# A change to a kernel

A Trainium2 kernel in Tile. Each change is traced through the code before it is run; then its result is given, and at the end why.

## The inputs

From the reference program:

~~~python
D_MODEL = 1024
BATCH = 1
SEQ = 512
DEPTH = 2
HEAD_DIM = 64
N_SB_HEADS = 4
N_MOBA_HEADS = 4
N_MLA_HEADS = 4
N_NSA_HEADS = 4
N_MEM_HEADS = 4
MEM_LEN = 256
BRANCH_W = 4 * HEAD_DIM
N_BRANCHES = 5
Q_BLOCK = 128
MOBA_BLOCK = 256
MOBA_TOPK = 3
MLA_Q_RANK = 256
MLA_KV_RANK = 128
MLA_NOPE = 64
MLA_ROPE = 32
MLA_V = 64
ROPE_THETA = 10000.0
NSA_CMP_LEN = 32
NSA_CMP_STRIDE = 16
NSA_SEL_LEN = 64
NSA_TOPN = 16
NSA_WINDOW = 512
NSA_PHI_HIDDEN = 128
N_GROUPS = 4
EXPERTS_PER_GROUP = 4
N_EXPERTS = N_GROUPS * EXPERTS_PER_GROUP
D_EXPERT = 256
TOPK_IN_GROUP = 2
DEEPNORM_ALPHA = (2.0 * DEPTH) ** 0.25
DEEPNORM_BETA = (8.0 * DEPTH) ** -0.25
LN_EPS = 1e-5
RMS_EPS = 1e-6
NEG = -1e30
BIG = 1e30
IN_TOTAL = sum(IN_SIZES)
IN_SPLITS = tuple(int(c) for c in np.cumsum(IN_SIZES)[:-1])
kernel_name = 'hybrid_gated_sparse_mixers_hmoe'
~~~

The reference program's inputs, by name, type and shape:

~~~text
x: float32 [1, 512, 1024]
mem: float32 [1, 256, 1024]
w_in: float32 [2, 1024, 2860]
g_cq: float32 [2, 256]
g_ckv: float32 [2, 128]
w_uq: float32 [2, 256, 384]
w_ukv: float32 [2, 128, 512]
nsa_pe: float32 [2, 32, 64]
w_phi_k1: float32 [2, 2048, 128]
w_phi_k2: float32 [2, 128, 64]
w_phi_v1: float32 [2, 2048, 128]
w_phi_v2: float32 [2, 128, 64]
w_mem_kv: float32 [2, 1024, 512]
w_br: float32 [2, 5, 256, 1024]
w_gate: float32 [2, 5, 1024, 1024]
b_gate: float32 [2, 5, 1024]
w_out: float32 [2, 1024, 1024]
ln1_g: float32 [2, 1024]
ln1_b: float32 [2, 1024]
w_rg: float32 [2, 1024, 4]
b_rg: float32 [2, 4]
w_re: float32 [2, 4, 1024, 4]
b_re: float32 [2, 4, 4]
w_up: float32 [2, 16, 1024, 512]
w_down: float32 [2, 16, 256, 1024]
ln2_g: float32 [2, 1024]
ln2_b: float32 [2, 1024]
~~~

## The kernel

This version passes the check below. Parts that the changes do not touch are left out, as marked.

~~~python
import math
from contextlib import ExitStack
import numpy as np
import concourse.bass as bass
import concourse.tile as tile
from concourse import mybir
F32 = mybir.dt.float32
F32R = mybir.dt.float32r
BF16 = mybir.dt.bfloat16
I32 = mybir.dt.int32
U32 = mybir.dt.uint32
AF = mybir.ActivationFunctionType
ALU = mybir.AluOpType
AX = mybir.AxisListType
P = 128
D = 1024
S = 512
# ... lines 18 to 26 left out
CAP = 112
NE = 16
DE = 256
SLOPES = [2.0 ** (-2.0 * (h + 1)) for h in range(4)]
def host_constants():
# ... lines 32 to 40 left out
        cs[:, i, :NCMP] = np.where(d >= 0, d, BIGN)
    c["cstrip"] = cs
    half = 16
    freqs = np.power(np.float32(10000.0), -np.arange(half, dtype=np.float32) / np.float32(half)).astype(np.float32)
    ang = np.arange(S, dtype=np.float32)[None, :] * freqs[:, None]
    cos, sin = np.cos(ang).astype(np.float32), np.sin(ang).astype(np.float32)
    r = np.concatenate([cos, cos, -sin, sin], 0)
    c["rope"] = np.concatenate([r, r], 0)
    m = np.zeros((P, 2, P), np.float32)
    m[:, 0] = np.eye(P)
    m[:, 1] = np.triu(np.ones((P, P)), 1)
    q = np.arange(P)
    c["mask"] = np.where(np.arange(P + 1)[None, :] <= q[:, None], 0.0, -1e30).astype(np.float32)
    c["mats"] = m
    v = np.zeros((P, 48), np.float32)
    v[:, 0] = q >= 31
    v[:, 32:48] = np.arange(16, 0, -1) / 64.0
    v[:, 8:24] = float(CAP) * np.arange(16)
    v[:, 24:28] = SLOPES
    c["vec"] = v
    c["iota"] = np.tile(np.arange(CAP, dtype=np.float32), (P, 1))
    return c
class Trunk:
    def __init__(self, tc, A, C, out, dbg=None, upto=None):
# ... lines 65 to 71 stand in the diff
    def dump(self, name, ap):
        if name in self.dbg:
            self.nc.sync.dma_start(self.dbg[name], ap)
    def sb(self, pool, shape, tag, dt=F32):
        return pool.tile(shape, dt, tag=tag, name=self.nm(tag))
    def ps(self, tag, shape=(P, 512)):
        return self.pp[tag].tile(list(shape), F32, tag=tag, name=self.nm(tag))
    def hi(self, out, in_, scale=None, eng="act"):
        nc = self.nc
        if eng == "act":
            if scale is None:
                return nc.scalar.copy(out, in_)
            elif isinstance(scale, float):
                return nc.scalar.activation(out, in_, AF.Copy, scale=scale)
            else:
                return nc.scalar.activation(out, in_, AF.Copy, scale=scale)
        else:
            if scale is None:
                return nc.vector.tensor_copy(out, in_)
            else:
                return nc.vector.tensor_scalar(out, in_, scale, None, ALU.mult)
    def lo(self, out, in_, hi, scale=None, eng="dve"):
        nc = self.nc
        e = nc.vector if eng == "dve" else nc.gpsimd
        if scale is None:
# ... lines 97 to 119 stand in the diff
        self.mm(out, al, bh, False, stop)
    def tr(self, out, in_, k=P):
        return self.nc.tensor.transpose(out, in_, self.ident[:k, :k])
    def load_w(self, src, shape, tag="rw", pool=None):
        t = self.sb(pool or self.wp, [P, 1024 if tag == "rw" else 256], tag)
        n = 1
        for x in shape:
            n *= x
        v = t[:, :n]
        if len(shape) == 2:
            v = v.rearrange("p (a b) -> p a b", a=shape[0])
        if src is not None:
            self.loaded = self.nc.sync.dma_start(v, src)
        return v
    def after(self, i):
        return self.tc.issue_after(i.ins) if i else ExitStack()
    def split_w(self, raw, tag="wh", eng="dve", pool=None, after=(None, None)):
        a, b = raw.shape[1:]
        n = a * b if tag == "bh" else 1024
        t = self.sb(pool or self.wp, [P, 2, n], tag, F32R)
        h, l = (t[:, i, : a * b].rearrange("p (a b) -> p a b", a=a) for i in range(2))
        with self.after(after[0]):
            self.hi(h, raw)
        with self.after(after[1]):
# ... lines 144 to 147 left out
    def fm_tile(self, wh, wl, M=P, N=S, x=None, cut=1):
        o = self.ps("f")
        xh, xl = (self.xh, self.xl) if x is None else x
        for c in range(cut):
            n = slice(c * N // cut, (c + 1) * N // cut)
            for k in range(KT):
                for m, (a, b) in enumerate(((wh, xh), (wh, xl), (wl, xh))):
                    self.mm(o[:M, n], a[:, k, :M], b[:, k, n], c + k + m == 0, k == KT - 1 and m == 2, skip_group_check=cut > 1)
        return o
    def fm_chunk(self, w, c0, use, n=2, cut=1):
        for j in range(n):
            h, l = self.split_w(self.load_w(self.cols(w, c0 + j * P, P), (KT, P)))
            use(j, self.fm_tile(h, l, cut=cut))
            yield
    def tm_chunk(self, w, c0, use, x=None, nt=NT, outer="k"):
        xh, xl = (self.xh, self.xl) if x is None else x
        o = [self.ps("f") for _ in range(nt // 2)]
        hl = {}
        def part(g, kk, t):
# ... lines 167 to 172 left out
            for m, (a, b) in enumerate(((xh, h), (xh, l), (xl, h))):
                self.mm(d, a[:, k, sl], b[:, kk, :], k == 0 and m == 0 and t % 2 == 0, k == KT - 1 and m == 2, skip_group_check=True)
# ... lines 175 to 179 left out
        for t in range(nt):
# ... lines 181 to 183 left out
            use(t, o[t // 2][:, 256 * (t % 2) : 256 * (t % 2) + 256])
            yield
    H2 = (slice(0, 64), slice(64, 128))
    def q_stack(self, ps, rows, scale):
        q = self.sb(self.ap, [P, S], "qk", F32R)
        other = self.H2[rows.start == 0]
# ... lines 190 to 192 left out
    def k_pair(self, ps, n=S):
        out = []
        for r in self.H2:
            other = self.H2[r.start == 0]
            t = [self.sb(self.ap, [P, S], "qk", F32R) for _ in range(S // n - 1 or 2)]
# ... lines 198 to 202 left out
            out.append((kh, kl))
        return out
    def v_split(self, ps, nh=4):
# ... lines 206 to 210 left out
    def score_block(self, i, L, passes, strip, slope=1.0, gate=None, causal=False):
# ... lines 212 to 214 left out
        n = len(passes)
        for j, (qq, kk) in enumerate(passes):
            self.mm(s[:, :L], qq(sl), kk(slice(0, L)), j == 0, j == n - 1)
        if causal:
            nc.vector.tensor_tensor(s[:, sl], s[:, sl], self.mask[:, :P], ALU.subtract)
        e = self.sb(self.ap, [P, 516], "ne")
        st = self.sb(self.ap, [P, 4], "st")
        mn = st[:, 0:1]
        if strip is not None:
            nc.vector.tensor_tensor_reduce(e[:, :L], s[:, :L], strip, slope, 3.0e38, ALU.add, ALU.min, accum_out=mn)
            src = e[:, :L]
        else:
            nc.vector.tensor_reduce(mn, s[:, :L], AX.X, ALU.min)
            src = s[:, :L]
        nc.scalar.activation(e[:, :L], src, AF.Exp, bias=mn, scale=-1.0, accum_out=st[:, 1:2])
        nc.vector.reciprocal(st[:, 2:3], st[:, 1:2])
        if gate is None:
            nc.vector.tensor_scalar(e[:, :L], e[:, :L], st[:, 2:3], None, ALU.mult)
        else:
            nc.vector.tensor_scalar(e[:, :L], e[:, :L], st[:, 2:3], gate, ALU.mult, ALU.mult)
        return e
    def to_pt(self, e, nb, dst):
        h, l = dst
        ts = []
        def turn(b):
# ... lines 240 to 252 stand in the diff
        self.nc.vector.tensor_tensor(o32[at, :], pv[0:64, :S], tmp[0:64, :], ALU.add)
    def o_split(self, o32):
        o = self.sb(self.gp, [P, 2, S], "oh", F32R)
        h, l = o[:, 0, :], o[:, 1, :]
        self.hi(h, o32)
        self.lo(l, o32, h)
        return h, l
    def o_tile(self):
        return self.sb(self.gp, [P, S], "oo")
    def pt_tiles(self):
        h = self.sb(self.ap, [P, 13 * P], "pth", F32R)
        l = self.sb(self.ap, [P, 13 * P], "ptl", F32R)
        return h, l
    def causal_dst(self, pt, i, rev=False):
        out = []
        for t in pt:
            v = t.rearrange("p (c q) -> p c q", q=P)
            a = v[:, i : i + 3 * i + 1 : 3, :]
# ... lines 271 to 277 stand in the diff
            for m, t in enumerate(pt):
                self.mm(pv[:, P * j : S], vt(j), t[:, c0 : c0 + n], start and j == 0 and m == 0, stop and j == NT - 1 and m == 1)
    def causal_head(self, passes, vt, strip=0, slope=1.0):
        pt = self.pt_tiles()
        for i in range(NT):
            L = P * (i + 1)
# ... lines 284 to 292 stand in the diff
        A = self.A
        self.mk, self.mv = [], []
        mt = [self.sb(self.ap, [P, 2, MEM], "qk", F32R) for _ in range(KT)]
        for t in range(2):
            raw = self.load_w(A["mem"][0, t * P : (t + 1) * P, :], (D,))
            for g in range(2):
                x = self.ps(("pt", "s")[t])
                for j in range(4):
                    k = 4 * g + j
                    self.tr(x[:, j * P : (j + 1) * P], raw[:, k * P : (k + 1) * P])
                for j in range(4):
                    h = mt[4 * g + j][:, 0, t * P : (t + 1) * P]
                    self.hi(h, x[:, j * P : (j + 1) * P])
                    self.lo(mt[4 * g + j][:, 1, t * P : (t + 1) * P], x[:, j * P : (j + 1) * P], h)
        yield
        x = [self._K([m[:, i] for m in mt]) for i in range(2)]
        w = A["w_mem_kv"][l]
        for _ in self.tm_chunk(w, 256, lambda t, ps: self.mv.append(self.v_split(ps)), x, 2):
            pass
        yield
        for j in range(2):
            h, lw = self.split_w(self.load_w(self.cols(w, j * P, P), (KT, P)))
            self.mk += self.k_pair(self.fm_tile(h, lw, N=MEM, x=x), MEM)
        yield
    class _K:
        def __init__(self, tiles):
            self.tiles = tiles
        def __getitem__(self, at):
            return self.tiles[at[1]][:, at[2]]
    def mem_q(self, l, cut=1):
        self.mq = []
        def use(j, ps):
            for r in self.H2:
                self.mq.append(self.q_stack(ps, r, -0.125))
        yield from self.fm_chunk(self.A["w_in"][l], 2604, use, cut=cut)
    def mem_att(self, l, out):
        for pr in range(2):
            o32 = self.o_tile()
            out.append(o32)
            for hh in range(2):
                h = 2 * pr + hh
                q, k = self.mq[h], self.mk[h]
                pt = self.pt_tiles()
                for i in range(NT):
# ... lines 337 to 348 stand in the diff
        self.sv = []
        yield from self.tm_chunk(self.A["w_in"][l], 512, lambda t, ps: self.sv.append(self.v_split(ps)), outer=outer)
    def sb_qkv(self, l):
        w = self.A["w_in"][l]
        self.sq, self.sk = [], []
        def useq(j, ps):
            for r in self.H2:
                self.sq.append(self.q_stack(ps, r, 0.125))
        def usek(j, ps):
            self.sk += self.k_pair(ps)
        yield from self.fm_chunk(w, 0, useq)
        yield from self.fm_chunk(w, 256, usek)
    def sb_att(self, l, out):
        nc = self.nc
        for pr in range(2):
            o32 = self.o_tile()
            out.append(o32)
            for hh in range(2):
                h = 2 * pr + hh
                passes = self.std_passes(self.sq[h], self.sk[h])
                pt = self.pt_tiles()
                for i in range(NT):
                    L = P * (i + 1)
                    s = self.ps("s")
                    sl = slice(i * P, L)
                    for j, (qq, kk) in enumerate(passes):
                        self.mm(s[:, :L], qq(sl), kk(slice(0, L)), j == 0, j == 1)
                    nc.vector.tensor_tensor(s[:, sl], s[:, sl], self.mask[:, 1:], ALU.add)
                    t = self.sb(self.ap, [P, 516], "ne")
                    nc.scalar.activation(t[:, :L], s[:, :L], AF.Tanh, scale=0.5)
                    nc.vector.tensor_scalar(t[:, :L], t[:, :L], -0.5, 0.5, ALU.mult, ALU.add)
                    u = self.sb(self.ap, [P, 516], "ne")
                    nc.vector.memset(u[:, L : L + 1], 1.0)
                    nc.vector.tensor_tensor_scan(u[:, :L][:, ::-1], t[:, :L][:, ::-1], self.zeros.to_broadcast([P, L]), 1.0, ALU.mult, ALU.add)
# ... lines 383 to 391 stand in the diff
        w = self.A["w_in"][l]
        self.bq, self.bk, self.bv = [], [], []
        def useq(j, ps):
            for r in self.H2:
                self.bq.append(self.q_stack(ps, r, -0.125 / SLOPES[len(self.bq)]))
        def usek(j, ps):
            self.bk += self.k_pair(ps)
        yield from self.fm_chunk(w, 768, useq)
        yield from self.fm_chunk(w, 1024, usek)
        yield from self.tm_chunk(w, 1280, lambda t, ps: self.bv.append(self.v_split(ps)))
    def moba_att(self, l, out):
        for pr in range(2):
            o32 = self.o_tile()
            out.append(o32)
# ... lines 406 to 413 stand in the diff
        nc, A = self.nc, self.A
        w = A["w_in"][l]
        SC = -(96.0 ** -0.5)
        self.lq, self.lk, self.lv = [], [], []
        cq, sq, cc = {}, {}, {}
        for j, c0 in ((2, 1792), (0, 1536), (1, 1664)):
            h, lw = self.split_w(self.load_w(self.cols(w, c0, P), (KT, P)))
            p = self.fm_tile(h, lw)
            cq[j] = self.sb(self.ap, [P, S], "mt")
            nc.scalar.copy(cq[j], p)
            sq[j] = self.sb(self.ap, [P, 516], "ne")
            nc.scalar.activation(sq[j][:, :S], p, AF.Square)
            if j == 2:
                ss = self.sb(self.ap, [P, 16], "st8")
            o = self.ps("s")
            for t in range(NT):
                self.mm(o[:, 2 * t : 2 * t + 2], sq[j][:, t * P : (t + 1) * P], self.ones[:, 0:2], True, True)
            if j == 1:
                nc.vector.tensor_tensor(ss[:, 8:16], o[:, 0:8], ss[:, 8:16], ALU.add)
            else:
                nc.vector.tensor_copy(ss[:, 0:8] if j == 2 else ss[:, 8:16], o[:, 0:8])
            if j != 0:
                yield
        raw = self.load_w(None, (KT, 44))
        nc.sync.dma_start(raw[:, :, 0:32], self.cols(w, 1920, 32))
        nc.sync.dma_start(raw[:, :, 32:44], self.cols(w, 2592, 12))
        u = self.sb(self.wp, [P, 2, 1024], "wh", F32R)
# ... lines 441 to 466 left out
        def normed(c, js):
            rb = self.ps("s")
            for t in range(NT):
                self.tr(rb[:, t * P : (t + 1) * P], rk[:, c + 2 * t : c + 2 * t + 1].to_broadcast([P, P]))
# ... lines 471 to 479 left out
        for part in range(2):
# ... lines 481 to 485 left out
            us.append(u)
        yield
        ch, cl = cc[2][:, 0, :], cc[2][:, 1, :]
        for pr in range(2):
# ... lines 490 to 492 left out
            for r in self.H2:
# ... lines 494 to 499 left out
                self.lk.append((ka, kb))
            yield
        for t in range(NT):
# ... lines 503 to 505 left out
            self.lv.append(self.v_split(vp))
# ... lines 507 to 513 left out
        for h in range(4):
# ... lines 515 to 518 left out
            qp = self.ps("f")
            for k in range(2):
                self.mm3(qp, u[:, 0, k, :], u[:, 1, k, :], cc[k][:, 0, :], cc[k][:, 1, :], k == 0, k == 1)
            qa = self.sb(self.ap, [P, S], "qk", F32R)
            qb = self.sb(self.ap, [P, S], "qk", F32R)
            self.hi(qa[0:64, :], qp[0:64, :], SC)
            self.lo(qb[0:64, :], qp[0:64, :], qa[0:64, :], SC)
            r = self.sb(self.ap, [P, S], "ot")
            r2 = self.sb(self.ap, [P, S], "ot")
            nc.vector.tensor_tensor(r[64:96, :], qp[64:96, :], self.rope[64:96, :], ALU.mult)
            nc.vector.tensor_tensor(r2[64:96, :], qp[96:128, :], self.rope[96:128, :], ALU.mult)
            nc.vector.tensor_tensor(r[64:96, :], r[64:96, :], r2[64:96, :], ALU.add)
            self.hi(qa[64:96, :], r[64:96, :], SC)
            self.lo(qb[64:96, :], r[64:96, :], qa[64:96, :], SC)
            self.lq.append((qa, qb))
            yield
    def mla_att(self, l, out):
        for pr in range(2):
            o32 = self.o_tile()
            out.append(o32)
            for hh in range(2):
                h = 2 * pr + hh
                (qa, qb), (ka, kb) = self.lq[h], self.lk[h]
                K = slice(0, 96)
# ... lines 543 to 550 stand in the diff
        nc, A = self.nc, self.A
        w = A["w_in"][l]
        pe = self.sb(self.ap, [P, 2, 2, 64], "kt")
        nc.sync.dma_start(pe[:16, :, 0, :], A["nsa_pe"][l].rearrange("(a b) d -> a b d", b=2))
        nc.sync.dma_start(pe[:16, :, 1, :], A["nsa_pe"][l].rearrange("(a b) d -> a b d", b=2))
        pep = self.ps("f")
        for b in range(2):
            self.nc.tensor.transpose(pep[:, 16 * b : 16 * b + 16], pe[:16, b, :, :].rearrange("p a d -> p (a d)"), self.ident[:16, :16])
        peT = self.sb(self.ap, [P, 32], "peT")
        nc.scalar.copy(peT, pep[:, :32])
        def tile_of(c0, c1):
            raw = self.load_w(None, (KT, P))
            nc.sync.dma_start(raw[:, :, 0:64], self.cols(w, 2208 + c0, 64))
            nc.sync.dma_start(raw[:, :, 64:128], self.cols(w, 2208 + c1, 64))
            return self.fm_tile(*self.split_w(raw))
        cmp_ps = tile_of(0, 64)
        x2 = []
        for m in range(2):
            x = self.sb(self.ap, [P, 16, 32], "ne")
            r = self.H2[m]
            for b in range(2):
                base = cmp_ps[r, :S].rearrange("p (n a b) -> p b a n", a=8, b=2)
                for half in range(2):
                    src = base[:, b, :, half : half + NCMP]
                    add = peT[r, 16 * b + 8 * half : 16 * b + 8 * half + 8].unsqueeze(2).to_broadcast([64, 8, NCMP])
                    nc.vector.tensor_tensor(x[64 * b : 64 * b + 64, 8 * half : 8 * half + 8, :NCMP], src, add, ALU.add)
            x2.append(x)
        yield
        gel = []
        for m, nm in enumerate(("w_phi_k1", "w_phi_v1")):
            hp = self.ps("f")
            for g in range(2):
                w1 = self.load_w(A[nm][l, 1024 * g : 1024 * g + 1024, :].rearrange("(a p) f -> p a f", p=P), (8, P))
                for a in range(8):
                    self.mm(hp[:, :NCMP], w1[:, a, :], x2[m][:, 8 * g + a, :NCMP], g + a == 0, g * a == 7)
# ... lines 586 to 596 left out
            gel.append(g)
            if m == 0:
                yield
        w2 = self.sb(self.ap, [P, 2, 64], "kt")
# ... lines 601 to 603 left out
        self.mm(kc[0:64, 0:32], w2[:, 0, :], gel[0][:, 1, :], True, True)
# ... lines 605 to 609 left out
        vc = self.ps("f")
        self.mm(vc[0:32, 0:64], gel[1][:, 1, :], w2[:, 1, :], True, True)
        self.vc = self.sb(self.ap, [P, 4, P], "mt", F32R)
        nc.vector.tensor_copy(self.vc.rearrange("p a b -> p (a b)"), self.zeros.to_broadcast([P, S]))
        for h in range(4):
            r = slice(32 * h, 32 * h + 32)
            self.hi(self.vc[r, h, 0:64], vc[0:32, :64])
            self.lo(self.vc[r, h, 64:128], vc[0:32, :64], self.vc[0:32, 0, 0:64])
# ... lines 618 to 620 left out
        for r in self.H2:
            kh = self.sb(self.ap, [P, S], "qk", F32R)
            kl = self.sb(self.ap, [P, S], "qk", F32R)
            for o in self.H2:
                self.hi(kh[o, :], kk[r, :S])
            for o in self.H2:
                self.lo(kl[o, :], kk[r, :S], kh[r, :])
            self.nk.append((kh, kl))
# ... lines 629 to 632 left out
        self.nv = []
        vp = self.ps("f")
        for t in range(NT):
            self.tr(vp[:, t * P : (t + 1) * P], v32[:, t * P : (t + 1) * P])
        for t in range(NT):
            self.nv.append(self.v_split(vp[:, t * P : (t + 1) * P], 2))
        yield
        self.nq = []
        def useq(j, ps):
            for r in self.H2:
                self.nq.append(self.q_stack(ps, r, -0.125 / SLOPES[len(self.nq)]))
        yield from self.fm_chunk(w, 1952, useq)
    def nsa_att(self, l, out):
        nc = self.nc
        sc = self.sb(self.ap, [P, 516], "ne")
        for g in range(2):
            s = self.ps("s")
            for ii in range(2):
                i = 2 * g + ii
                for h in range(4):
                    c = (ii * 4 + h) * 64
                    self.mm(s[:, c : c + 64], self.nq[h][:, i * P : (i + 1) * P], self.kc.rearrange("p a b -> p (a b)"), True, True)
# ... lines 655 to 661 left out
        sv = sc[:, :S].rearrange("p (x n) -> p x n", n=32)
        st = self.sb(self.ap, [P, 3, 16], "cst")
        nc.vector.tensor_reduce(st[:, 0, :], sv, AX.X, ALU.min)
        nc.vector.tensor_tensor(sv, sv, st[:, 0, :].unsqueeze(2).to_broadcast([P, 16, 32]), ALU.subtract)
        s4 = sc[:, :S].rearrange("p (i h n) -> p h i n", h=4, n=32)
        for h in range(4):
            nc.scalar.activation(s4[:, h], s4[:, h], AF.Exp, scale=-SLOPES[h])
        nc.vector.tensor_reduce(st[:, 1, :], sv, AX.X, ALU.add)
        nc.vector.reciprocal(st[:, 2, :], st[:, 1, :])
        g0 = self.gate[:, :, 0:12:3]
        nc.vector.tensor_tensor(st[:, 2, :].rearrange("p (i h) -> p i h", h=4), st[:, 2, :].rearrange("p (i h) -> p i h", h=4), g0, ALU.mult)
        nc.vector.tensor_scalar(st[:, 2, 0:4], st[:, 2, 0:4], self.vec[:, 0:1], None, ALU.mult)
        nc.vector.tensor_tensor(sv, sv, st[:, 2, :].unsqueeze(2).to_broadcast([P, 16, 32]), ALU.mult)
        pc = self.sb(self.ap, [P, 2, S], "cp", F32R)
        self.to_pt(sc, 4, [pc[:, m, :].rearrange("p (b q) -> p b q", q=P) for m in range(2)])
        for pr in range(2):
            o32 = self.o_tile()
            out.append(o32)
            for hh in range(2):
                h = 2 * pr + hh
                q = self.nq[h]
                pts = []
                for m in range(2):
                    pt = self.pt_tiles()
                    for i in range(NT):
                        e = self.score_block(i, P * (i + 1), self.std_passes(q, self.nk[m]),
                                             self.strip[:, 384 - P * i : 512], SLOPES[h], gate=self.gate[:, i, 3 * h + 1 + m : 3 * h + 2 + m])
# ... lines 689 to 701 stand in the diff
        nc, A = self.nc, self.A
        if first:
            self.mg = self.sb(self.base, [P, KT, S], "mg")
        os = [self.o_split(x) for x in o]
        for f in range(KT):
            bh, bl = self.split_w(self.load_w(A["w_br"][l, b][:, f * P : f * P + P].rearrange("(k p) f -> p k f", p=P), (2, P), "rb", self.gp), "bh", pool=self.gp)
            h, lw = self.split_w(self.load_w(self.cols(A["w_gate"][l, b], f * P, P), (KT, P)))
            gp = self.fm_tile(h, lw)
            t = self.sb(self.gp, [P, S], "gt")
            nc.scalar.activation(t, gp, AF.Tanh, bias=self.bgh[:, b * 8 + f : b * 8 + f + 1], scale=0.5)
            yield
            bp = self.ps("f")
            for k in range(2):
                self.mm3(bp, bh[:, k, :], bl[:, k, :], *os[k], k == 0, k == 1)
            m = self.mg[:, f, :]
            if first:
                nc.vector.scalar_tensor_tensor(m, t, 1.0, bp, ALU.add, ALU.mult)
            else:
                nc.vector.scalar_tensor_tensor(t, t, 1.0, bp, ALU.add, ALU.mult)
                i = nc.gpsimd.tensor_tensor(m, m, t, ALU.add)
                if l == 0 and b in (1, 2):
                    self.fill_rows(8 * b - 8 + f, i)
            yield
    def setup(self):
        nc, C = self.nc, self.C
        cp = self.cp
        def ld(name, shape, src=None, tag=None):
            t = cp.tile(shape, F32, tag=tag or name, name=tag or name)
# ... lines 730 to 763 left out
        ps = self.ps("f")
# ... lines 765 to 769 left out
    def x_tile(self, src, t, tag="f"):
        for g in range(2):
            x = self.ps(tag)
            for j in range(4):
                self.tr(x[:, j * P : (j + 1) * P], src[:, (4 * g + j) * P : (4 * g + j + 1) * P])
# ... lines 775 to 778 left out
    def weave(self, parts, order):
        for c in order:
            next(parts[c], None)
        for g in parts.values():
            for _ in g:
                pass
        self.flush()
    def start(self, l):
        A = self.A
        if l == 0:
            self.new_x()
            xs = []
            for t in range(NT):
                xs.append(self.sb(self.ap, [P, D], ("pth", "ptl", "cp", "cp")[t]))
                self.nc.sync.dma_start(xs[t], A["x"][0, t * P : (t + 1) * P, :])
            for t in range(NT):
                self.x_tile(xs[t], t, ("f", "pv")[t % 2] if t < 0 else "f")
# ... lines 796 to 800 left out
            for _ in kv:
                pass
            self.layer_cols(l)
            for _ in self.sb_v(l):
                pass
        else:
            g = dict(m=self.mem_kv(l), v=self.sb_v(l, "t"), **dict(zip("0123", self.combine(l - 1))))
            a, d = (self.hid, self.last)[self.hold]
            with self.tc.issue_after(a.ins), self.tc.issue_after(d.ins):
# ... lines 810 to 814 left out
                for c in "mv":
                    for _ in g[c]:
                        pass
                for _ in self.mem_q(l, 2):
                    pass
    def mixer(self, l):
# ... lines 821 to 823 left out
        for n, (b, att) in enumerate(seq):
            outs.append((b, []))
# ... lines 826 to 835 left out
    def fill_rows(self, n, after):
        with self.tc.issue_after(after.ins):
            self.nc.gpsimd.dma_start(self.xd[n * CAP : (n + 1) * CAP, :].rearrange("p (a c) -> p a c", c=S),
                                     self.rope[:CAP].unsqueeze(1).to_broadcast([CAP, 2, S]))
    def mean_rstd(self, st, eps=LN_EPS):
        nc = self.nc
        mv = self.sb(self.rp, [P, 4], "mv")
        nc.vector.bn_aggr(mv[:, 0:2], st)
        nc.vector.tensor_scalar(mv[:, 1:2], mv[:, 1:2], eps, None, ALU.add)
        nc.gpsimd.tensor_tensor(mv[:, 2:3], mv[:, 1:2], self.mhalf[:, 0:1], ALU.pow)
        nc.vector.tensor_scalar(mv[:, 3:4], mv[:, 0:1], -1.0, None, ALU.mult)
        return mv[:, 3:4], mv[:, 2:3]
    def ln_params(self, which, l, pool, tag):
        t = self.sb(pool, [P, 2, D], tag)
        for j, n in enumerate(("g", "b")):
            self.q(1).dma_start(t[:, j, :], self.A[f"ln{which}_{n}"][l].unsqueeze(0).to_broadcast([P, D]))
# ... lines 852 to 854 left out
    def w_out(self, l, h_dram):
# ... lines 856 to 861 left out
        def weights(n):
            while len(wt) < min(n, len(pieces)):
# ... lines 864 to 875 left out
        with tc.tile_pool(name=f"hr{l}", bufs=1, reuse_waits="tile") as hrp:
# ... lines 877 to 881 left out
            def tick(n=1):
                for x in list(todo):
                    x[0] -= n
                    while x[0] <= 0:
                        d = next(x[1], None)
                        if d is None:
                            todo.remove(x)
                            break
                        x[0] = d
            for p in range(2):
                ts = (2 * p, 2 * p + 1)
                o = {(t, half): self.ps("pv" if t % 2 and half else "f") for t in ts for half in range(2)}
                def mul(t, half, k):
# ... lines 895 to 897 left out
                    tick()
# ... lines 899 to 910 left out
                for t in ts:
                    g = self.rows_done(t, [o[t, half] for half in range(2)], hrs[t], gb, hrp)
                    for half in range(2):
# ... lines 914 to 917 left out
                        if half == 0:
                            todo.append([next(g), g])
                        else:
                            for x in todo:
                                x[0] = 0 if x[1] is g else x[0]
                            tick(0)
                    if p == 0:
                        rows(t + 2)
            while todo:
                tick()
    def rows_done(self, t, o, hr, gb, pool):
        nc = self.nc
        st = self.sb(self.rp, [P, 2, 6], "bst")
        lp = self.ps("pt")
        xT = []
        for half in range(2):
# ... lines 934 to 936 left out
            yield self.gap[0]
            xT.append(self.logits_in(hr, half, pool))
            yield 100 if half == 0 else self.gap[1]
# ... lines 940 to 969 left out
        yield self.gap[2]
# ... lines 971 to 982 left out
    def router_w(self, l, pool):
# ... lines 984 to 989 left out
        rb, tmp, sums = x[:, :20], x[:, 20:180].rearrange("p (k n) -> p k n", k=KT), x[:, 180:220]
# ... lines 991 to 998 left out
        self.mm(o[:, :40], self.ones[:, 0:1].to_broadcast([P, P]), sums, True, True)
        self.rb = self.sb(pool, [P, 2, 20], "rb")
        nc.vector.tensor_tensor(self.rb[:, 0, :], o[:, :20], rb, ALU.add)
        nc.vector.tensor_copy(self.rb[:, 1, :], o[:, 20:40])
    def logits_in(self, x, half, pool):
        xT = self.sb(pool, [P, 4, P], "h1T")
        ps = self.ps("s")
        for j in range(4):
            k = 4 * half + j
            self.tr(ps[:, j * P : (j + 1) * P], x[:, k * P : (k + 1) * P])
        self.copied = self.nc.scalar.copy(xT, ps.rearrange("p (k q) -> p k q", q=P))
        return xT
    def logits(self, o, xT, half):
        for j in range(4):
            k = 4 * half + j
            self.mm(o[:, :20], xT[:, j, :], self.wr[:, k, :], k == 0, k == KT - 1)
# ... lines 1015 to 1022 left out
        self.cb = self.sb(rp, [P, NT + 1, 16], "cb", BF16)
# ... lines 1024 to 1053 left out
    def places(self, t, mb, between=()):
# ... lines 1055 to 1057 left out
        rk = self.ps("pt")
        self.mm(rk[:, :16], self.onesb, self.cb[:, t, :], True, False)
        self.rank = self.nc.tensor.matmul(rk[:, :16], self.trib, mb, start=False, stop=True)
        slot, tmp = self.sb(rp, [P, 16], "slot"), self.sb(rp, [P, 2, 16], "rtmp")
# ... lines 1062 to 1075 left out
    def scatter(self, t):
        nc = self.nc
        for c in range(2):
# ... lines 1079 to 1083 left out
            self.scat.append(i)
    def route_rest(self):
        nc, rp = self.nc, self.rp
        V = nc.vector
        tot = self.ps("pt")
        self.mm(tot[:, :16], self.onesb, self.cb[:, NT, :], True, True)
# ... lines 1090 to 1095 left out
        w = self.sb(rp, [P, 8, NT, 2], "rw")
# ... lines 1097 to 1132 left out
    def swiglu(self, ps, pool, tag, n=P):
# ... lines 1134 to 1139 left out
    def past_capacity(self, l):
        nc, A = self.nc, self.A
        for t in range(NT):
            h1T = [self.sb(self.ap, [P, 4, P], "uw") for _ in range(2)]
            w1 = [self.sb(self.ap, [P, 512], "ne") for _ in range(2)]
            for g in range(2):
                ps = self.ps("s")
                for j in range(4):
                    self.tr(ps[:, j * P : (j + 1) * P], self.h1[:, t, (4 * g + j) * P : (4 * g + j + 1) * P])
                nc.scalar.copy(h1T[g], ps.rearrange("p (k q) -> p k q", q=P))
            for e in range(NE):
                up = self.ps("s")
                for k in range(KT):
                    nc.sync.dma_start(w1[k % 2], A["w_up"][l, e, P * k : P * k + P, :])
                    self.mm(up, h1T[k // 4][:, k % 4, :], w1[k % 2], k == 0, k == KT - 1)
                hh, au = self.sb(self.gp, [P, DE], "gt"), self.sb(self.ap, [P, 2 * DE], "uw")
                nc.scalar.activation(hh, up[:, :DE], AF.Tanh, scale=0.5)
                nc.scalar.copy(au, up[:, : 2 * DE])
                a, u = au[:, :DE], au[:, DE:]
                for x, op in ((a, ALU.mult), (a, ALU.add), (u, ALU.mult)):
                    nc.gpsimd.tensor_tensor(hh, hh, x, op)
                tp = self.ps("pv")
                for j in range(2):
                    self.tr(tp[:, j * P : (j + 1) * P], hh[:, j * P : (j + 1) * P])
                hT = self.sb(self.gp, [P, DE], "rb")
                nc.scalar.activation(hT, tp[:, :DE], AF.Copy, scale=0.5)
                y = [self.ps("s"), self.ps("s")]
                for j in range(2):
                    for half in range(2):
                        nc.sync.dma_start(w1[half], A["w_down"][l, e, P * j : P * j + P, 512 * half : 512 * half + 512])
                        self.mm(y[half], hT[:, j * P : (j + 1) * P], w1[half], j == 0, j == 1)
                for half in range(2):
                    c = slice(512 * half, 512 * half + 512)
                    x = self.sb(self.ap, [P, 512], "ne")
                    nc.scalar.activation(x, y[half], AF.Copy, scale=self.ow[:, t, e : e + 1])
                    nc.gpsimd.tensor_tensor(self.h1[:, t, c], self.h1[:, t, c], x, ALU.add)
    def load_pieces(self, l, n):
        nc, A = self.nc, self.A
        while len(self.pieces) < min(n, 6 * NE):
# ... lines 1179 to 1183 left out
            with self.after(self.held):
# ... lines 1185 to 1188 left out
            self.pieces.append(v)
# ... lines 1190 to 1192 left out
    def expert_split(self, n, after=(None, None)):
        if n not in self.hl:
            tag, pool = self.hl_slot()
            self.hl[n] = self.split_w(self.pieces[n], tag, "pool" if (n % 6 in self.pool_lo if n >= self.npre else n in self.pre_pool) else "dve", pool, after)
        return self.hl.pop(n) if n not in range(self.npre) else self.hl[n]
    def slots_one(self, out, e, t):
        self.nc.vector.tensor_scalar(out, self.iota, self.own[:, t, e : e + 1], 65536.0 - CAP * e, ALU.subtract, ALU.is_equal)
    def own_rows(self, e, ts):
        if 0 in ts:
            self.xp[e] = [self.ps("f") for _ in range(2)]
# ... lines 1203 to 1213 left out
    def expert_x(self, e):
        xh, xl = self.xT[:, e % 2, 0], self.xT[:, e % 2, 1]
        for g in range(2):
            if e in self.xp:
                x = self.xp[e][g]
            else:
                x = self.ps("s")
                for j in range(4):
                    k = 4 * g + j
                    self.tr(x[:, j * CAP : (j + 1) * CAP], self.rows_of(e)[:, k * P : (k + 1) * P], CAP)
# ... lines 1224 to 1226 left out
    def expert_up(self, l, e, j, after=(None, None)):
# ... lines 1228 to 1231 left out
        h, lw = self.expert_split(6 * e + j, after)
        up = self.up[e][:CAP]
        for kk in range(2):
            k = 2 * j + kk
            self.mm(up, xh[:, k, :], h[:, kk, :], k == 0, False)
            self.mm(up, xh[:, k, :], lw[:, kk, :], False, False)
            self.mm(up, xl[:, k, :], h[:, kk, :], False, k == KT - 1)
    def first_up(self, l):
# ... lines 1240 to 1242 left out
        for x, i in ((xh, 0), (xl, 0), (xh, 1)):
            for k in range(KT):
                self.mm(up[:CAP], x[:, k, :], w[k // 2][i][:, k % 2, :], x is xh and i == 0 and k == 0, i == 1 and k == KT - 1)
    def expert_down(self, l, e, j, hT, y):
# ... lines 1247 to 1249 left out
        for half in range(2):
            c = slice(512 * half, 512 * half + 512)
            self.mm(y[half], hT[:, 0, js], h[:, 0, c], j == 0, False)
            self.mm(y[half], hT[:, 0, js], lw[:, 0, c], False, False)
            self.mm(y[half], hT[:, 1, js], h[:, 0, c], False, j == 1)
# ... lines 1255 to 1281 left out
    def turn_kept(self):
        self.oT, w = [self.ps("s")[:CAP] for _ in range(2)], self.ps("f")
        self.ws = self.wl[:CAP, 4, 0]
        for i in range(2):
            for t in range(NT):
                self.tr(self.oT[i][:, t * P : (t + 1) * P], self.kept[:, i, t])
            for t in range(NT):
                self.mm(w[:CAP, i : i + 1], self.kept[:, i, t], self.we[:, t, i : i + 1], t == 0, t == NT - 1)
# ... lines 1290 to 1297 left out
    def expert_step(self, l, e):
        nc = self.nc
        more = e + 1 < NE
        hh = self.swiglu(self.up[e], *((self.ep, "sw") if more else (self.gp, "gt")), CAP)
        if 0 < e < NE - 1:
            self.expert_up(l, e + 1, 0)
        tp = self.ps("pv")
        for j in range(2):
            turned = self.tr(tp[:, j * CAP : (j + 1) * CAP], hh[:, j * P : (j + 1) * P], CAP)
# ... lines 1307 to 1312 left out
        y = [self.ps("pt")[:CAP], self.ps("pt")[:CAP]]
# ... lines 1314 to 1329 left out
    def keep(self, y, i, tag):
# ... lines 1331 to 1336 left out
        self.y.append((yh, yl))
        return h, r
    def last_experts(self, l, y):
        nc = self.nc
        self.nhi, self.y = 0, []
        one = [self.sb(self.gp, [P, S], "oo", F32R)[:CAP] for _ in range(2)]
# ... lines 1343 to 1345 left out
        self.ys.append(self.gather(2, [self.sb(self.ap, [P, D], "cp") for _ in range(2)]))
# ... lines 1347 to 1351 left out
        self.ys.append(self.gather(3, [x[:, 0], x[:, 1]]))
        y = self.expert_step(l, NE - 1)
        def add(t, after):
            with self.tc.issue_after(after.ins):
# ... lines 1356 to 1366 left out
    def combine(self, l):
        nc = self.nc
        gb = []
        for n in ("g", "b"):
            for half, tag in enumerate(("mt", "mt") if n == "g" else ("mt", "krh")):
                t = self.sb(self.ap, [P, 512], tag)
                nc.sync.dma_start(t, self.A[f"ln2_{n}"][l, 512 * half : 512 * half + 512].unsqueeze(0).to_broadcast([P, 512]))
                gb.append(t)
# ... lines 1375 to 1378 left out
        def parts(t):
# ... lines 1380 to 1383 left out
            for i, x in enumerate(halves):
                for j in range(2):
                    for k in range(2):
                        self.mm(ps[i], self.oT[j][:, t * P : (t + 1) * P], self.y[j][k][:, 512 * i : 512 * i + 512], j + k == 0, j + k == 2)
                    if j == 0 and self.pe_add[last]:
                        self.mm(ps[i], self.ident, x, False, False)
# ... lines 1390 to 1407 left out
    def open_gat(self, n):
        st = ExitStack()
        self.gp = self.bufs(st.enter_context(self.tc.tile_pool(name=f"gat{n}", bufs=1, reuse_waits="tile", side="right")))
# ... lines 1411 to 1415 left out
    def layer(self, l, gat, att):
# ... lines 1417 to 1420 left out
        for _ in self.gates(l, *last, False):
            pass
        gat.close()
        with tc.tile_pool(name=f"pre{l}", bufs=1, reuse_waits="tile") as pre:
            pre = self.bufs(pre)
            self.nhi, self.slot, self.pieces, self.held = 0, 0, [], None
            nrp, nre = self.BUFS["rp"], self.BUFS["re"]
            self.pre = pre
            self.slots = [(pre, "rp")] * nrp + [(self.wp, "rw")] * self.nrw
            self.w_out(l, self.A["x"][0] if l == 0 else self.hd)
            with tc.tile_pool(name=f"exp{l}", bufs=1, reuse_waits="tile") as ep:
                self.ep = self.bufs(ep)
                self.slots += [(self.ep, "re")] * nre
                self.iota = self.yb[:, 0, :CAP]
                self.oq.dma_start(self.iota, self.C["iota"])
                self.load_pieces(l, nrp + self.nrw + self.nfirst)
                i = [self.rows_in(e, nc.sync) for e in (1, 2, 3)][-1]
                with tc.issue_after(i.ins):
                    self.load_pieces(l, len(self.slots))
                self.hl = {}
                self.held = i
                for j in range(self.npre):
                    self.expert_split(j, (self.copied, self.xlo))
                y = self.experts(l)
                self.load_pieces(l, 6 * NE)
        gat, att = self.open_gat(l + 1), self.open_att(l + 1)
        self.last_experts(l, y)
        return gat, att
# ... lines 1449 to 1455 stand in the diff
    pe_add = False, True
    tags = ("pt",) * 8, ("s", "s", "f", "f", "f", "pv", "pt", "pt")
    gap, order = (3, 1, 4), "0m1mm021v3v2vc3v"
    wo_pool = ()
    neh = BUFS["eh"]
    pool_lo = (5,)
    qs = "pp"
    wq = "ssss"
    rest = 3
    orders = ('aaaqaaaaqaaaaaaaaaaaaqqa', 'gggqqgaaaaggaaaaaaggaaaaqqggggggaqqqqagagaaa', 'qaagaaggagqqaggaaaqaggaqaaaaqggaqqaaaaggqggqqggqq', 'ggqgaaaaaaaaaaagqgaaaggqagggggggqqqqgaaaaga', 'ggaaaaaaaaaggggggggaaaaaaaaaaaaaaaagaaaaaaaaaagggagg')
    x1 = 0
    class _Pool:
        def __init__(self, pool, bufs):
            self.pool, self.bufs = pool, bufs
        def tile(self, shape, dt, tag, name):
            return self.pool.tile(shape, dt, tag=tag, name=name, bufs=self.bufs.get(tag, 1))
    def bufs(self, pool):
        return self._Pool(pool, self.BUFS)
    def run(self):
        tc, nc = self.tc, self.nc
        self.cap = getattr(self, "cap", CAP)
        with ExitStack() as ctx:
            self.cp = ctx.enter_context(tc.tile_pool(name="const", bufs=1))
            self.wp = self._Pool(ctx.enter_context(tc.tile_pool(name="wts", bufs=1)), dict(rw=self.nrw, wh=self.nwh))
            self.rp = self.bufs(ctx.enter_context(tc.tile_pool(name="route", bufs=1)))
            self.base = self._Pool(ctx.enter_context(tc.tile_pool(name="base", bufs=1)), {})
            dp = ctx.enter_context(tc.tile_pool(name="rows", bufs=1, space=bass.MemoryType.DRAM))
# ... lines 1483 to 1486 left out
            for tag, n in (("f", 3), ("s", 2), ("pt", 2), ("pv", 1)):
                self.pp[tag] = ctx.enter_context(tc.tile_pool(name=f"ps_{tag}", bufs=n, space=bass.MemoryType.PSUM))
# ... lines 1489 to 1493 left out
            for l in range(DEPTH):
                gat, att = self.layer(l, gat, att)
                if self.upto == f"l{l}":
                    break
# ... lines 1498 to 1504 left out
def kernel(**inputs):
# ... lines 1506 to 1508 left out
    from concourse import mybir as _mybir
    from concourse.bass_utils import run_bass_kernel_spmd as _run
    nc = _bacc.Bacc("TRN2", target_bir_lowering=False, num_devices=1, dynamic_dma_scratch_size=4096)
    arrays, A, C = {}, {}, {}
    for name in _INS:
        a = _np.ascontiguousarray(inputs[name])
        arrays[f"in_{name}_dram"] = a
        A[name] = nc.dram_tensor(f"in_{name}_dram", a.shape, _mybir.dt.from_np(a.dtype), kind="ExternalInput").ap()
    for name, a in host_constants().items():
        arrays[f"const_{name}_dram"] = a
        C[name] = nc.dram_tensor(f"const_{name}_dram", a.shape, _mybir.dt.from_np(a.dtype), kind="ExternalInput").ap()
# ... lines 1520 to 1524 left out
~~~

## The check

Each version is built for the chip and then run in the instruction-level simulator with its race detector on. The run must end, and the outputs must be finite and agree with the reference within bounds. A version can fail by a data race, a semaphore race, a deadlock, NaN or inf, wrong values, a read of memory that it has not written, or a refusal by the build. The simulator fills memory that was never written with NaN and refuses most reads of bytes that still belong to an earlier tile. Tile gives a tile its slot at its first write; tiles of one tag take their slots in the order in which the code first writes them, while other ready work may be reordered; a deadlock over slots is found when the kernel is built.

## Change 1, to the kernel above

~~~diff
--- before.py
+++ after.py
@@ -65,7 +65,7 @@
         self.tc, self.nc, self.A, self.C, self.out = tc, tc.nc, A, C, out
         self.dbg, self.upto = dbg or {}, upto
         self.uid = 0
-        self.pend = []
+        self.pend, self.now, self.due, self.big = [], 0, 0, None
     def nm(self, s):
         self.uid += 1
         return f"{s}_{self.uid}"
@@ -97,23 +97,29 @@
             return e.tensor_tensor(out, in_, hi.bitcast(F32), ALU.subtract)
         return e.scalar_tensor_tensor(out, in_, scale, hi.bitcast(F32), ALU.mult, ALU.subtract)
     def mm(self, out, lhsT, rhs, start, stop, **kw):
-        self.nc.tensor.matmul(out, lhsT, rhs, start=start, stop=stop, **kw)
-        self.tick(rhs.shape[-1])
-    def tick(self, n):
-        if n < self.long:
+        i = self.nc.tensor.matmul(out, lhsT, rhs, start=start, stop=stop, **kw)
+        if rhs.shape[-1] >= self.long:
+            self.big = i
+            self.tick()
+    def tick(self):
+        if self.busy:
             return
-        for x in self.pend:
-            x[0] -= 1
-        if self.pend and self.pend[0][0] <= 0:
-            self.turn_next()
-    def turn_next(self):
-        x = self.pend.pop(0)
-        x[1]()
-        if self.pend:
-            self.pend[0][0] = max(self.pend[0][0], self.space)
-    def flush(self, n=0):
-        while len(self.pend) > n:
-            self.turn_next()
+        self.now += 1
+        while self.pend and max(self.pend[0][0], self.due) <= self.now:
+            if self.do_next():
+                break
+    def do_next(self):
+        _, gap, f = self.pend.pop(0)
+        self.busy = True
+        f()
+        self.busy = False
+        self.due = self.now + gap
+        return gap
+    def flush(self):
+        while self.pend:
+            self.do_next()
+    def later(self, f, gap=0, delay=0):
+        self.pend.append((self.now + delay, gap, f))
     def mm3(self, out, ah, al, bh, bl, start, stop):
         self.mm(out, ah, bh, start, False)
         self.mm(out, ah, bl, False, False)
@@ -240,13 +246,14 @@
             if b == 0:
                 ts.append(self.ps("pt"))
             t = ts[0]
-            self.tr(t[:, b * P : (b + 1) * P], e[:, b * P : (b + 1) * P])
+            with self.after(self.big if b else None):
+                self.tr(t[:, b * P : (b + 1) * P], e[:, b * P : (b + 1) * P])
             if b == nb - 1:
                 src = t[:, : nb * P].rearrange("p (b q) -> p b q", q=P)
                 self.hi(h, src)
                 self.lo(l, src, h)
         for b in range(nb):
-            self.pend.append([self.delay if b == 0 else 0, lambda b=b: turn(b)])
+            self.later(lambda b=b: turn(b), self.space if b < nb - 1 else max(1, self.gap_t - self.space * (nb - 1)), 0 if b else self.delay)
     def pv_out(self, pv, o32, at):
         tmp = self.sb(self.ap, [P, S], "ot")
         self.nc.scalar.copy(tmp[0:64, :], pv[64:128, :S])
@@ -271,7 +278,6 @@
             out.append(a)
         return out
     def causal_pv(self, pv, pt, vt, start, stop):
-        self.flush()
         for j in range(NT):
             n = S - P * j
             c0 = (j + 3 * j) * P
@@ -284,9 +290,11 @@
             e = self.score_block(i, L, passes, self.strip[:, 384 - P * i : 512] if strip == 0 else None, slope, causal=strip == 1)
             self.to_pt(e, i + 1, self.causal_dst(pt, i))
             yield
-        pv = self.ps("pv")
-        self.causal_pv(pv, pt, vt, True, True)
-        return pv
+        def out(use):
+            pv = self.ps("pv")
+            self.causal_pv(pv, pt, vt, True, True)
+            use(pv)
+        return lambda use: self.later(lambda: out(use))
     def std_passes(self, q, k):
         return [(lambda sl: q[:, sl], lambda sl, x=x: x[:, sl]) for x in k]
     def mem_kv(self, l):
@@ -337,12 +345,13 @@
                     e = self.score_block(i, MEM, self.std_passes(q, k), None)
                     self.to_pt(e, 2, [t.rearrange("p (c q) -> p c q", q=P)[:, i : i + 5 : 4, :] for t in pt])
                     yield
-                self.flush()
-                pv = self.ps("pv")
-                for j in range(2):
-                    for m in range(2):
-                        self.mm(pv[:, :S], self.mv[j][:, h, :], pt[m][:, 512 * j : 512 * j + 512], j == 0 and m == 0, j == 1 and m == 1)
-                self.pv_out(pv, o32, self.H2[hh])
+                def end(h=h, hh=hh, pt=pt, o32=o32):
+                    pv = self.ps("pv")
+                    for j in range(2):
+                        for m in range(2):
+                            self.mm(pv[:, :S], self.mv[j][:, h, :], pt[m][:, 512 * j : 512 * j + 512], j == 0 and m == 0, j == 1 and m == 1)
+                    self.pv_out(pv, o32, self.H2[hh])
+                self.later(end)
                 yield
             self.dump(f"o_mem{pr}_{l}", o32)
     def sb_v(self, l, outer="k"):
@@ -383,9 +392,11 @@
                     nc.vector.tensor_tensor(t[:, :L], u[:, 1 : L + 1], u[:, :L], ALU.subtract)
                     self.to_pt(t, i + 1, self.causal_dst(pt, i))
                     yield
-                pv = self.ps("pv")
-                self.causal_pv(pv, pt, lambda j: self.sv[j][:, h, :], True, True)
-                self.pv_out(pv, o32, self.H2[hh])
+                def end(h=h, hh=hh, pt=pt, o32=o32):
+                    pv = self.ps("pv")
+                    self.causal_pv(pv, pt, lambda j: self.sv[j][:, h, :], True, True)
+                    self.pv_out(pv, o32, self.H2[hh])
+                self.later(end)
                 yield
             self.dump(f"o_sb{pr}_{l}", o32)
     def moba_qkv(self, l):
@@ -406,8 +417,8 @@
             for hh in range(2):
                 h = 2 * pr + hh
                 q, k = self.bq[h], self.bk[h]
-                pv = yield from self.causal_head(self.std_passes(q, k), lambda j: self.bv[j][:, h, :], 0, SLOPES[h])
-                self.pv_out(pv, o32, self.H2[hh])
+                pv = yield from self.causal_head(self.std_passes(q, k), lambda j, h=h: self.bv[j][:, h, :], 0, SLOPES[h])
+                pv(lambda x, o32=o32, hh=hh: self.pv_out(x, o32, self.H2[hh]))
                 yield
             self.dump(f"o_moba{pr}_{l}", o32)
     def mla_qkv(self, l):
@@ -543,8 +554,8 @@
                 passes = [(lambda sl: qa[K, sl], lambda sl: ka[K, sl]),
                           (lambda sl: qa[K, sl], lambda sl: kb[K, sl]),
                           (lambda sl: qb[K, sl], lambda sl: ka[K, sl])]
-                pv = yield from self.causal_head(passes, lambda j: self.lv[j][:, h, :], 1)
-                self.pv_out(pv, o32, self.H2[hh])
+                pv = yield from self.causal_head(passes, lambda j, h=h: self.lv[j][:, h, :], 1)
+                pv(lambda x, o32=o32, hh=hh: self.pv_out(x, o32, self.H2[hh]))
                 yield
             self.dump(f"o_mla{pr}_{l}", o32)
     def nsa_qkv(self, l):
@@ -689,13 +700,14 @@
                         self.to_pt(e, i + 1, self.causal_dst(pt, i))
                         yield
                     pts.append(pt)
-                self.flush()
-                pv = self.ps("pv")
-                self.mm(pv, self.vc[:, h, :], pc[:, 0, :], True, False)
-                self.mm(pv, self.vc[:, h, :], pc[:, 1, :], False, False)
-                for m in range(2):
-                    self.causal_pv(pv, pts[m], lambda j, m=m: self.nv[j][:, m, :], False, m == 1)
-                self.pv_out(pv, o32, self.H2[hh])
+                def end(h=h, hh=hh, pts=pts, o32=o32):
+                    pv = self.ps("pv")
+                    self.mm(pv, self.vc[:, h, :], pc[:, 0, :], True, False)
+                    self.mm(pv, self.vc[:, h, :], pc[:, 1, :], False, False)
+                    for m in range(2):
+                        self.causal_pv(pv, pts[m], lambda j, m=m: self.nv[j][:, m, :], False, m == 1)
+                    self.pv_out(pv, o32, self.H2[hh])
+                self.later(end)
                 yield
             self.dump(f"o_nsa{pr}_{l}", o32)
     def gates(self, l, b, o, first):
@@ -1449,7 +1461,8 @@
     BUFS = dict(rb=2, bh=2, gt=2, oo=4, oh=2, qk=18, v=6, ne=3, st=6, ot=2, mt=3, cp=2, uw=3,
                 wo=5, hr=3, h1T=2, mv=2, s1=2, bst=2, sw=2, hT=2, rp=20, re=4, eh=2, rtmp=2, rbig=2, y=8)
     nrw, nwh = 4, 3
-    long, delay, space = 256, 10, 2
+    busy = False
+    long, delay, space, gap_t = 256, 12, 2, 10
     nfirst, npre = 0, 4
     pre_pool = 4,
     hold = 1
~~~

### Trace

1. The hunks, in order.
- `__init__`: `pend` gains companions `now`, `due`, `big`.
- `mm`/`tick`/`flush`: `mm` keeps the matmul as `self.big` when N >= `long` (256). `do_next`, `later` and a `busy` guard replace the countdown.
- `to_pt`: each transpose with b >= 1 is traced under `self.after(self.big)`; PSUM tag `pt`, sources mostly tag `ne`.
- `causal_pv`: `flush()` removed.
- `causal_head`, `mem_att`, `sb_att`, `moba_att`, `mla_att`, `nsa_att`: the PV product (tag `pv`, reading `pth`/`ptl`) and `pv_out` are deferred by `later`.
- Constants: `delay` 10 to 12, new `gap_t = 10`, `busy = False`.

2. Names and closures. Does a deferred body see a rebound variable? `end(h=h, hh=hh, pt=pt, o32=o32)` binds early, and the `moba`/`mla` lambdas bind `h=h`. `pt` in `causal_head` and `pc` in `nsa_att` are assigned once per call. `self.big` holds the matmul's return, and `after` takes `i.ins` from it. These bindings are sound.

3. Re-entry. Can a deferred PV matmul start another entry inside itself? `do_next` sets `busy = True` around `f()`, and `tick` returns on it. `self.big = i` is still updated there, so PV matmuls with N >= 256 can become `big`.

4. Is PV traced before its transposes? `pend` is popped only at index 0, and a head's turns are appended before its `end`. The next head's turns come later. Hence the writes of `pth`/`ptl` and their reads by PV keep code order, although `pt_tiles()` is called early, since a slot is taken at the first write. The slot count of `pth` is not among the printed lines (`nsa_att` holds two pairs in either version).

5. Are outputs complete before `gates` reads them? `weave` ends with `self.flush()`, which now empties everything, the deferred `end` bodies included. The `dump` of an unfinished `o32` only matters with debugging names.

6. What did the removed flushes bound? Formerly each head ended with a flush, so at most the entries of one head (four tiles for moba or mem, eight for NSA) stood pending, and the turns had no edge to a recent matmul. A turn traced late could be scheduled early, as soon as its `e` was ready. Now the backlog crosses heads, and a turn's b >= 1 transposes are pinned behind the latest long matmul. Can that matmul depend on the release of the turn's own source?

7. Chain of slots. Take score blocks numbered s_m and e_m. Tag `s` has 2 banks and `ne` has 3 slots by the printed `BUFS`. The first matmul of s_m needs s_{m-2} released, so e_{m-2} must have been written, since `tensor_tensor_reduce` reads s and writes e. e_{m-2} needs a free `ne` slot, and `ne` tiles are first written in code order. If three older e tiles wait for transposes pinned behind s_m, nothing can move.

8. Concrete run on the last order string, `'ggaaaaaaaaaggggggggaaaaaaaaaaaaaaaagaaaaaaaaaagggagg'`. It holds 36 `a` and 16 `g`. `nsa_att` yields 9 times per head, 36 in all, and `gates` yields 16 times, so `a` is NSA attention and `g` is a gate. A score block has two passes of N = 128(i+1): i = 0 gives no tick, i = 1, 2, 3 give two each. A gate gives 24 ticks in its first half and 6 in its second.

9. First nine `a`: `sc` and eight tiles are pushed, 12 ticks. The eight `g` give 4*(24+6) = 120 ticks. A tile costs about 10 (1 block: 10; 4 blocks: 2+2+2+4), so nine tiles, about 90, drain. Their edges name gate matmuls, which use tag `f` and do not need `s` or `ne`. Reordering lets them go ahead, so this part closes.

10. The sixteen `a`, counter restarted at 0, tiles numbered from e0. Head 1: e0 at 0, e1 at 2, e2 at 4, e3 at 6, e4 at 6, e5 at 8, e6 at 10, e7 at 12. At 12 the one-block turn of e0 is traced and `due` becomes 22. Head 2: e8 at 12, up to e14 at 22, where e1's b=0 is traced. Fourteen tiles are out, and the backlog is thirteen.

11. One `g` moves the counter from 22 to 46: e1 b=1 at 24, e2 at 32, 34, 36, e3 b=0, 1, 2 at 42, 44, 46. All these edges still name gate matmuls.

12. The next `a` is head 2's last block, s_15. Its second matmul makes the counter 48, and e3's b=3 is traced with `self.big` equal to that s_15 matmul. So e3 is not released before s_15 runs. e4 has one block and no edge, so it can be released. e5 and e6 have b >= 1 transposes traced later still, with `big` at s_15 or beyond.

13. Close the loop. The `ne` slots hold e3, e5 and e6 (e6 takes e4's slot). e7 has no slot. In code order e13 comes after e7, so e13 is never written, s_13 never released, s_15 never issued, e3 never transposed. This is a cycle: e3 -> s_15 -> e13 -> e7 -> e3, e5 or e6. The scheduler cannot reorder out of it, because the `issue_after` edge is part of the trace.

14. Does another count of ticks rescue it? The following nine `a` add only 12 ticks for eight more tiles, so more turns are pinned behind score matmuls far ahead of their sources. The first string has the same shape: a run of thirteen `a` with 2 ticks per mem block. Lines that open `ap` are not printed; a larger `ne` there would have to cover roughly a dozen tiles, against the printed 3.

15. Other candidates. Tile orders reads and writes by itself, so deferral alone gives no data race. No new operand shapes or engines appear, and `pt` and `pv` keep their order of first writes.

16. Weighing. The only fault found is the slot cycle, and it follows from printed counts (`ne=3`, two `s` banks, the order string) on every schedule. Uncertainty lies in the unseen opening of `ap` and in the unseen lines of `mixer`. The forecast is that the build reports a deadlock over slots.

Verdict before the run: it deadlocks (chance of passing: 17 in 100).

### Result

The version deadlocked.

~~~text
DeadlockException: Deadlock detected!
Tile cb_3167_16164 (needed by I-16165, InstMemset from kernel.py::1036) is waiting for a slot of tag 'cb' of pool 'route' (bufs=1); all of that tag's slots are held by cb_1046_5426.
Tile kt_669_3501 (needed by I-3502, InstDMACopy from kernel.py::612) is waiting for a slot of tag 'kt' of pool 'att0' (bufs=1); all of that tag's slots are held by kt_579_3068.
Tile rb_292_1586 (needed by I-1587, InstDMACopy from kernel.py::138) is waiting for a slot of tag 'rb' of pool 'gat0' (bufs=2); all of that tag's slots are held by rb_219_1232, rb_244_1340.
Tile bh_220_1234 (needed by I-1235, InstTensorCopy from kernel.py::83) is waiting for a slot of tag 'bh' of pool 'gat0' (bufs=2); all of that tag's slots are held by bh_181_1025, bh_188_1070.
Tile pt_155_911 (needed by I-912, InstMatmult from kernel.py::128) is waiting for a slot of tag 'pt' of pool 'ps_pt' (bufs=2); all of that tag's slots are held by pt_136_825, pt_154_896.
Tile ne_131_814 (needed by I-817, InstActivation from kernel.py::235) is waiting for a slot of tag 'ne' of pool 'att0' (bufs=3); all of that tag's slots are held by ne_112_761, ne_125_796, ne_128_805.
Tile pth_119_779 (needed by I-901, InstTensorCopy from kernel.py::83) is waiting for a slot of tag 'pth' of pool 'att0' (bufs=1); all of that tag's slots are held by pth_93_679.
Tile s_139_833 (needed by I-834, InstMatmult from kernel.py::100) is waiting for a slot of tag 's' of pool 'ps_s' (bufs=2); all of that tag's slots are held by s_130_811, s_135_822.
Tile wh_222_1239 (needed by I-1240, InstTensorCopy from kernel.py::83) is waiting for a slot of tag 'wh' of pool 'wts' (bufs=3); all of that tag's slots are held by wh_190_1075, wh_194_1107, wh_199_1143.
Tile rw_294_1591 (needed by I-1592, InstDMACopy from kernel.py::138) is waiting for a slot of tag 'rw' of pool 'wts' (bufs=4); all of that tag's slots are held by rw_221_1237, rw_246_1345, rw_271_1464, rw_283_1531.
[cut]
~~~

## Trying a fix

Steps 7 and 14 found it: `ne_112` is transposed behind I-835 of `s_139`; `s_130` waits on `ne_131`; `ne_125` on `pt_154`, then `pth_93`, then `ne_112`. The edge must never name a matmul that needs its source released; only `to_pt` knows both.

~~~diff
--- before.py
+++ after.py
@@ -67,4 +67,5 @@
         self.uid = 0
         self.pend, self.now, self.due, self.big = [], 0, 0, None
+        self.made = 0
     def nm(self, s):
         self.uid += 1
@@ -74,4 +75,5 @@
             self.nc.sync.dma_start(self.dbg[name], ap)
     def sb(self, pool, shape, tag, dt=F32):
+        self.made += tag == "ne"
         return pool.tile(shape, dt, tag=tag, name=self.nm(tag))
     def ps(self, tag, shape=(P, 512)):
@@ -242,4 +244,5 @@
     def to_pt(self, e, nb, dst):
         h, l = dst
+        made = self.made
         ts = []
         def turn(b):
@@ -247,5 +250,5 @@
                 ts.append(self.ps("pt"))
             t = ts[0]
-            with self.after(self.big if b else None):
+            with self.after(self.big if b and self.made - made < 2 else None):
                 self.tr(t[:, b * P : (b + 1) * P], e[:, b * P : (b + 1) * P])
             if b == nb - 1:
~~~

A turn keeps its edge only while at most one `ne` tile was made after its source, so no score matmul named by the edge can wait for that source. Older turns go unpinned and can be scheduled as their sources become ready, as in the passing version. The risk is a second loop through `qk`, `v` or `f` slots in a later mixer, where work now deferred across heads meets left-out lines. A pass is more likely than not. Chance of passing: 77 in 100.

The patched version passed the check.

The run confirms that `self.made - made < 2` cures the fault for the check; no chip ran the patched version. The deferral across heads stays; the edge of turns overtaken by two `ne` tiles is given up. It does not prove 2 the largest safe limit. The forecast's "at most one `ne` tile was made after its source" holds in `sb_att` too: `u` is made before `to_pt` reads the count, but the next `t` and `u` are made with no matmul between them, so the edge is kept only while `u` alone was made after its source.

## Why change 1 failed

The deciding rule comes from the code and the message: a tile waits while all slots of its tag are held, and an edge added by `issue_after`, though it asks only for the order of scheduling and not for a wait, can close a cycle with those slots, though no data asks for this one. Before the change the transposes carried no such edge, so the scheduler could run them as soon as their source was ready, and each head ended with a flush.

On a chip. The build stops while the instructions are being ordered, so no program exists and nothing reaches a chip.

The trace in hindsight. The forecast was right, and step 7 decided it: pinned transpose, `s` slot, `ne` slot. Steps 8 to 13 place the cycle in NSA; the message shows an earlier one, likely in the first attention, with `pth` and `pt` closing it. The NSA cycle is not run.

Step 6, "eight for NSA", is false: the first head also queues `sc`, so nine. Step 14, "a run of thirteen `a`", is false: the first string's runs are 3, 4, 12 and 1, which makes 20 and matches `mem_att`'s yields. The tick counts of steps 9 to 12 recount correctly. What follows from them is told wrongly: the 12 ticks of the nine `a` run from 49 to 60 and hold only e4's turn, at 52, which has no edge, so step 14's "more turns are pinned behind score matmuls" is false. The turns of e5 and e6 begin at 62 and 72, inside gates, so their edges name gate matmuls, which step 9 lets go ahead. The pins alone therefore do not close step 13's loop. If `pth` has one slot there too, e4's copies wait for the PV of the pair that e3 still has to fill, so e3 and e4 hold both `pt` slots and e5 gets none; that would close it, but the trace does not name it. Step 16's "on every schedule" is not shown.

The message settles step 14's doubt (`ne` has 3 slots) and step 4's (`pth` has 1 in `att0`). The unseen opening of `ap` and body of `mixer` were rightly marked.

To carry over. When a change pins an older tile's last readers behind a recent instruction, follow that instruction's own slot needs (here `s`, then `ne`) and check that none waits for the release of the older tile.
